# A change to a kernel

A Trainium2 kernel in raw Bass. Each change is traced through the code before it is run; then its result is given, and at the end why.

## The inputs

From the reference program:

~~~python
D_MODEL = 1024
BATCH = 1
SEQ = 512
DEPTH = 2
N_A_LAYERS = DEPTH // 2
N_B_LAYERS = DEPTH - N_A_LAYERS
EXPAND = 2
D_A = EXPAND * D_MODEL
POOL_WINDOWS = (2, 4, 8, 16)
N_POOL_GROUPS = len(POOL_WINDOWS)
POOL_GW = D_A // N_POOL_GROUPS
ATTN_PAIRS = ((128, 1), (512, 4), (2048, 16))
N_GROUPS = len(ATTN_PAIRS)
N_HEADS = 16
HEAD_DIM = D_MODEL // N_HEADS
D_B = N_HEADS * HEAD_DIM
BLK = 128
DN_ALPHA = (2 * DEPTH) ** 0.25
DN_BETA = (8 * DEPTH) ** -0.25
LN_EPS = 1e-5
NEG_INF = -1e30
DEPTH_2 = 1
MIX_W = 1024
CONV_K = 3
CONV_GROUPS = 8
HEAD_DIM_2 = 64
N_KV = 4
HPG = N_HEADS // N_KV
KV_W = N_KV * HEAD_DIM_2
L_CMP = 32
STRIDE_CMP = 16
CMP_HIDDEN = 128
L_SEL = 64
N_SEL_BLOCKS = 16
WINDOW = 512
Q_BLOCK = 16
CHUNK = 128
GM_GROUPS = 8
GM_GW = MIX_W // GM_GROUPS
N_BRANCH = 3
EPS = 1e-6
NEG = -1e30
A_OFF = 0
A_COLS = 4 * MIX_W
B_OFF = A_OFF + A_COLS
B_COLS = 2 * MIX_W + 6 * KV_W + 3 * N_HEADS
C_OFF = B_OFF + B_COLS
C_COLS = 3 * MIX_W
G_OFF = C_OFF + C_COLS
def setup_inputs(seed=0):
    out = dict(first_inputs(seed))
    for name, value in second_inputs(seed + 1).items():
        if name != "x":
            out[name + "_2"] = value
    for name, value in third_inputs(seed + 2).items():
        if name != "x":
            out[name + "_3"] = value
    return out
def setup_inputs(seed=0):
    import zlib
    import numpy as np
    out = dict(_drawn_inputs(seed))
    spreads = {}
    factors = {'norm2_w_3': 3.184}
    for name, (base, spread) in spreads.items():
        noise = np.random.default_rng([zlib.crc32(name.encode()), seed]).standard_normal(out[name].shape)
        drawn = base * np.exp(spread * noise) if base else spread * noise
        out[name] = __import__('jax').numpy.asarray(drawn.astype(out[name].dtype))
    for name, factor in factors.items():
        out[name] = (out[name] * factor).astype(out[name].dtype)
    return out
~~~

## The kernel

This version passes the check below. Parts that the changes do not touch are left out, as marked.

~~~python
import math
import numpy as np
import concourse.bass as bass
from concourse import mybir
from contextlib import ExitStack
F32 = mybir.dt.float32
F32R = mybir.dt.float32r
ACT = mybir.ActivationFunctionType
ALU = mybir.AluOpType
AX = mybir.AxisListType
P = 128
S = 512
D = 1024
KT = D // P
DEPTH = 2
ALPHA = (2 * DEPTH) ** 0.25
LN_EPS = 1e-5
EPS = 1e-6
NH, HD, NG = 16, 64, 3
RING = 8
# ... lines 21 to 26 left out
CTX = 256
CH = 128
LEVELS = 7
EARLY = 6
MOD_FIRST = 8
EARLY_G2 = 6
KEPT = 16
KEPT_FIRST = 20
# ... lines 35 to 46 left out
    at, out = 0, {}
# ... lines 48 to 55 left out
def hybrid_jobs():
    pre = [(n, i) for n in ("kc", "vc", "ks", "kw") for i in range(2)] + [("v", q) for q in range(4)]
# ... lines 58 to 60 left out
    slots = []
# ... lines 62 to 90 left out
def build(nc, d, out_t):
# ... lines 92 to 94 left out
    with ctx:
# ... lines 96 to 109 left out
        def sem(name):
            phase_sems.append(nc.alloc_semaphore(name=name))
            return phase_sems[-1]
# ... lines 113 to 128 left out
        psum = ctx.enter_context(nc.psum_tensor("psum", [P, 8, S], F32))
# ... lines 130 to 136 left out
        def tiles(t0, n):
            return arena[:, t0 * S:(t0 + n) * S].rearrange("p (k n) -> p k n", n=S)
# ... lines 139 to 143 left out
        mean_d = ccol("mean_d", 0, P)
        mean_h = ccol("mean_h", 0, P)
        w_in = [lasting(f"w_in{s}") for s in range(RING)]
        w_used = lasting("w_used")
# ... lines 148 to 152 left out
        bk_free = [lasting(f"bk_free{b}") for b in range(8)]
# ... lines 154 to 159 left out
        def bank_take(pe, b):
            if bk_uses[b]:
                pe.wait_ge(bk_free[b], bk_uses[b])
            bk_uses[b] += 1
        def stay_busy(pe, b, n):
            bank_take(pe, b)
            for i in range(n):
                last = nc.tensor.matmul(psum[:, b], mean_d, con[:, 0:S], start=True, stop=True)
            last.then_inc(bk_free[b], 1)
# ... lines 169 to 189 left out
        def keep_high(act, t, j, hi, hi_in, kept):
            act.wait_ge(w_in[t % RING], 16 * (t // RING + 1))
            if j >= len(hi):
                act.wait_ge(kept, 32 * (j - len(hi) + 1))
# ... lines 194 to 200 left out
        def keep_store(sp, t, j, hi, lo_in, kept, to):
            sp.wait_ge(lo_in, j + 1)
            sp.dma_start(half_store[to, 0], hi[j % len(hi)].bitcast(F32)).then_inc(kept, 16)
            sp.dma_start(half_store[to, 1], lo_part(t).bitcast(F32)).then_inc(kept, 16)
        def halve_tiles(pool, t0, n, by_act=()):
            highs = 0
            for t in range(t0, t0 + n):
                i = split_no[t]
                src = ring[:, t % RING * 1024:(t % RING + 1) * 1024]
# ... lines 210 to 212 left out
                else:
# ... lines 214 to 216 left out
                    if t == 0:
# ... lines 218 to 222 left out
                        nc.gpsimd.tensor_scalar(hi_part(t)[:, 256:], src[:, 256:], 1.0, 1.0, ALU.mult, ALU.mult)
                        pool.drain()
                        nc.gpsimd.tensor_tensor(lo_part(t)[:, 256:], src[:, 256:], hi_part(t)[:, 256:].bitcast(F32),
                                                ALU.subtract)
                        pool.drain().then_inc(w_split, 1)
                        continue
                    nc.gpsimd.tensor_scalar(hi_part(t), src, 1.0, 1.0, ALU.mult, ALU.mult)
                    pool.drain()
                nc.gpsimd.tensor_tensor(lo_part(t), src, hi_part(t).bitcast(F32), ALU.subtract)
                pool.drain().then_inc(w_split, 1)
        def parts_of(t, width=P):
            return (w.rearrange("p (b m) -> p b m", m=width) for w in (hi_part(t), lo_part(t)))
        def three(out, w_hi, w_lo, a_hi, a_lo, start, stop):
# ... lines 236 to 242 stand in the diff
                bank_take(pe, bank)
            for k in range(KT):
                if lo_sem is not None:
                    pe.wait_ge(lo_sem, k0 + k + 1)
                if kept is not None and k == KT - 1:
# ... lines 248 to 253 stand in the diff
            for t, bank in jobs:
                pe.wait_ge(w_split, split_no[t] + 1)
                bank_take(pe, bank)
                parts.append((bank, *parts_of(t)))
            for k in range(KT):
                pe.wait_ge(lo_sem, k + 1)
                for i, (bank, w_hi, w_lo) in enumerate(parts):
                    last = three(psum[:, bank], w_hi[:, k], w_lo[:, k], hi[k], lo[k], k == 0, k == KT - 1)
# ... lines 262 to 265 left out
        m2_row_in, m2_turned, c_in = lasting("m2_row_in"), lasting("m2_turned"), lasting("c_in")
        mod2 = small[:, 16:40].rearrange("p (m i) -> p m i", i=1)
        mod3 = small[:, 88:184].rearrange("p (m i) -> p m i", i=2)
        c2, c3 = (vecs[:, 256 * i:256 * (i + 1)].rearrange("p (k i) -> p k i", i=32) for i in range(2))
        b_ada = par[:, PCOL["b_ada"]:PCOL["b_ada"] + 24]
        def strip_product(vec, k, bank, w):
# ... lines 272 to 297 stand in the diff
                            pe.wait_ge(a_sem, KT)
                        w_hi, w_lo = parts_of(w0)
                        bank_take(pe, m % 4)
# ... lines 301 to 361 stand in the diff
                low(KT - 1)
# ... lines 363 to 391 stand in the diff
                t = t0 + q
                pe.wait_ge(w_in[t % RING], 16 * (t // RING + 1))
                for kk in range(2):
                    k = 2 * q + kk
                    last = strip_product(vec, k, bank, wide(t % RING)[:, kk])
                last.then_inc(w_used, 1)
        def mod_row(act, t0, row, bank, row_in):
            act.wait_ge(w_used, t0 + 4)
            nc.scalar.activation(row, psum[:, bank], ACT.Copy).then_inc(bk_free[bank], 1)
            act.drain().then_inc(row_in, 1)
        def mod_turn(pe, g, row, n_vec, bank, row_in, turned):
            pe.wait_ge(row_in, g + 1)
            bank_take(pe, bank)
            for m in range(4):
                last = nc.tensor.matmul(psum[:, bank, n_vec * m:n_vec * (m + 1)], row[:, m * P:(m + 1) * P],
                                        ccol("strips", 0, n_vec), start=True, stop=True)
            last.then_inc(turned, 1)
# ... lines 409 to 418 left out
        def mod_out(dve, g, dst, n_vec, bias, bank, turned):
# ... lines 420 to 425 left out
            last.then_inc(bk_free[bank], 1)
        def first_block(block):
# ... lines 428 to 449 left out
            O0 = Q0 + 56 + 4 * MOD_FIRST + KEPT_FIRST
# ... lines 451 to 524 left out
            def _(dve):
# ... lines 526 to 531 left out
                for k in range(KT):
                    dve.wait_ge(x_hi_in, k + 1)
                    nc.vector.tensor_tensor(x_lo[k], x_in[:, k], x_hi[k].bitcast(F32),
                                            ALU.subtract).then_inc(x_lo_in, 1)
                def low(o):
                    dve.wait_ge(p_hi_in, o + 1)
                    nc.vector.tensor_tensor(p_lo[o], pl[:, o], p_hi[o].bitcast(F32),
                                            ALU.subtract).then_inc(p_lo_in, 1)
                dve.wait_ge(con_got, 16)
                for o in range(16):
                    dve.wait_ge(u_in, o + 1)
                    g = o // 4
                    src = ubuf[o % 2]
                    u = src
                    for level in range(g + 1):
# ... lines 547 to 549 left out
                        src = dst
# ... lines 551 to 553 left out
                    nc.vector.scalar_tensor_tensor(pl[:, o], src[:, PADS:], 1.0 / WINDOWS[g],
                                                   u[:, PADS:], ALU.mult,
                                                   ALU.subtract).then_inc(u_free, 1)
# ... lines 557 to 591 left out
            def _(dve):
                def low(o):
                    dve.wait_ge(g_hi_in, o + 1)
                    nc.vector.tensor_tensor(g_lo[o], sg[:, o], g_hi[o].bitcast(F32),
                                            ALU.subtract).then_inc(g_lo_in, 1)
# ... lines 597 to 609 left out
            h_hi, h_lo = singles(32, 8), singles(40, 8)
            h_sem = residual_norm(block, W0, 2, g_hi, g_lo, g_lo_in, x_in, tiles(24, KT), h, h_hi, h_lo,
# ... lines 612 to 624 left out
            def _(pe):
                for i in range(6):
                    g = i % 3
                    for q in range(4):
# ... lines 629 to 631 left out
                        for kk in range(2):
# ... lines 633 to 635 left out
                            for j in range(4):
# ... lines 637 to 640 left out
                                a_hi, a_lo = h_hi[k][:, cols_], h_lo[k][:, cols_]
# ... lines 642 to 654 left out
            def _(act):
                for i in range(6):
                    act.wait_ge(w_used, V0 + 4 * i + 4)
                    if i == 0:
                        act.wait_ge(m2_turned, 2)
# ... lines 660 to 669 left out
            o_hi, o_lo = singles(11, KT), singles(63, KT)
            z_b = tiles(24, KT)
# ... lines 672 to 694 left out
            o_hi_in, o_lo_in = sem("a_o_hi_in"), sem("a_o_lo_in")
# ... lines 696 to 705 left out
            def evacuate(act, p, i):
# ... lines 707 to 710 left out
                else:
                    out, src = qk_tile(p % 2, i), psum[:, b]
                    if i != 3:
                        out, src = out.rearrange("p (r n) -> p r n", r=4), src.rearrange("p (n r) -> p r n", r=4)
                    nc.scalar.activation(out, src, ACT.Copy,
                                         scale=HD ** -0.5 if i < 3 else 1.0).then_inc(bk_free[b], 1)
# ... lines 717 to 737 left out
            def _(pe):
                def qk(n):
# ... lines 740 to 744 left out
                    rows, others = slice(off, off + HD), slice(HD - off, P - off)
# ... lines 746 to 750 left out
                    for c, to in enumerate(strips):
                        k0 = P * max(0, c - 1)
# ... lines 753 to 759 left out
                def output_begin(m):
                    pe.wait_ge(w_split, split_no[O0 + m] + 1)
                    w_hi, w_lo = parts_of(O0 + m)
                    bank_take(pe, 1)
                    for k in range(KT - 1):
                        if m == 0:
                            pe.wait_ge(o_lo_in, k + 1)
# ... lines 767 to 775 left out
                for n in range(NU):
# ... lines 777 to 789 left out
                    if filler(n) is not None:
                        f = 7 * p + n % UN
                        kept = (kept_in, 32 * (keeps.index(f) + 1)) if f in keeps else None
# ... lines 793 to 819 left out
            def _(dve):
# ... lines 821 to 849 left out
                def low(p):
                    dve.wait_ge(o_hi_in, p + 1)
                    nc.vector.tensor_tensor(o_lo[p], gated[:, p], o_hi[p].bitcast(F32),
                                            ALU.subtract).then_inc(o_lo_in, 1)
                def begun(m):
                    dve.wait_ge(w_used, O0 + m + 1)
                    nc.vector.scalar_tensor_tensor(z_b[:, m], h[:, m], ALPHA, psum[:, 1], ALU.mult,
                                                   ALU.add).then_inc(bk_free[1], 1)
# ... lines 858 to 873 left out
                for b in (0, 2, 3, 4, 5, 6, 7):
                    dve.sem_inc(bk_free[b], 1)
                low(PAIRS - 1)
            @block.scalar
            def _(act):
# ... lines 879 to 883 left out
                def high(p):
                    act.wait_ge(gate_done, p + 1)
                    nc.scalar.activation(o_hi[p], gated[:, p], ACT.Copy).then_inc(o_hi_in, 1)
# ... lines 887 to 890 left out
                for n in range(NU):
# ... lines 892 to 917 left out
                    if n in mod_steps:
# ... lines 919 to 922 left out
                            act.wait_ge(pv_done, 16)
                        mod_row(act, mod_at(g), mod_row_at(g), 1, m3_row_in)
                    if n in high_at:
                        high(high_at[n])
# ... lines 927 to 942 stand in the diff
            keep_before = {post[n]: j for j, n in enumerate(keep_at)}
            with_kept = []
            for job in post:
                if job in keep_before:
# ... lines 947 to 956 stand in the diff
                t += 4 if job[0] == "mod" else 1
            END = t
            P0 = at[post[0]]
            x = tiles(0, KT)
            h = tiles(16, KT)
            h_hi, h_lo = singles(8, KT), singles(16, KT)
# ... lines 963 to 965 left out
            rows2 = [tiles(60 + i, 1)[:, 0] for i in range(2)]
# ... lines 967 to 971 left out
            sq, st = tiles(62, 2), tiles(64, 2)
# ... lines 973 to 997 left out
            rooted_s, scaled_k = sem("h_root"), sem("h_scaled")
            h_hi_in, h_lo_in = sem("h_hi_in"), sem("h_lo_in")
# ... lines 1000 to 1003 left out
            ws = arena[:, 36 * S:38 * S].rearrange("p (g i) -> p g i", i=P)
            bank_of = {job: i % 4 for i, job in enumerate(pre[:8])}
            @block.sync
            def _(sp):
                sp.dma_start(tiles(46, 1)[:, 0, 0:KT * 48], d["w_gl"]).then_inc(gl_w_in, 16)
                for i in range(2):
                    sp.dma_start(stack[i][:, 4], d["pos"][:, i * HS:(i + 1) * HS]).then_inc(pos_in, 16)
                load_tiles(sp, T0 + RING, P0 - T0)
# ... lines 1012 to 1018 stand in the diff
                pool.dma_start(rel, d["rel"]).then_inc(rel_in, 16)
                pool.dma_start(cdist, d["cmp_dist"]).then_inc(rel_in, 16)
                for job in (pre + slots)[2:] + post[0:NHI]:
                    if job[0] != "mod":
                        halve_tiles(pool, at[job], 1)
            @block.tensor
            def _(pe):
                bank_take(pe, 4)
                for k in range(KT):
# ... lines 1028 to 1042 stand in the diff
                    w_hi, w_lo = parts_of(w, S)
                    for kk in range(2):
                        k = 2 * q + kk
                        for j in range(4):
# ... lines 1047 to 1049 left out
                            nc.tensor.matmul(psum[:, 4 + j], h_hi[k][:, cols_], w_hi[:, kk], start=(k == 0), stop=False)
                            nc.tensor.matmul(psum[:, 4 + j], h_lo[k][:, cols_], w_hi[:, kk], start=False, stop=False)
                            last = nc.tensor.matmul(psum[:, 4 + j], h_hi[k][:, cols_], w_lo[:, kk], start=False,
# ... lines 1053 to 1078 left out
                for k in range(KT):
                    cols_ = slice(48 * k, 48 * (k + 1))
                    last = three(psum[0:48, 3], wgl_hi[:, cols_], wgl_lo[:, cols_], h_hi[k], h_lo[k],
                                 k == 0, k == KT - 1)
                last.then_inc(gl_done, 1)
            @block.scalar
            def _(act):
                act.wait_ge(summed_k, KT)
# ... lines 1087 to 1102 stand in the diff
                        act.drain().then_inc(pt_in, 1)
                        continue
                    both, g = stack[i // 2], i % 2 * 2
                    by_step = psum[:, b].rearrange("p (j r t) -> p t r j", r=8, t=2)
                    for rows, to, t in ((slice(0, HD), spare[0:HD, i, 0:HS], 1), (slice(HD, P), spare[HD:P, i, 0:HS], 0),
                                        (slice(0, HD), both[0:HD, g], 0), (slice(HD, P), both[HD:P, g + 1], 1)):
                        last = nc.scalar.activation(to.rearrange("p (r j) -> p r j", r=8), by_step[rows, t], ACT.Copy)
                        if t == 0 and rows.start:
# ... lines 1111 to 1123 left out
                for i in range(2):
                    nc.scalar.activation(hid[i], psum[:, i, 0:4 * N_CMP], ACT.Silu,
                                         bias=hb[:, i:i + 1]).then_inc(bk_free[i], 1)
                act.drain().then_inc(hid_in, 1)
                act.wait_ge(w_used, at["q", 0] + 1)
                nc.scalar.activation(qt[:, 0], psum[:, 7], ACT.Copy, scale=HD ** -0.5).then_inc(bk_free[7], 1)
# ... lines 1130 to 1141 left out
            def _(dve):
                for g in (2, 3):
                    mod_out(dve, g, mod2_g, 1, b_ada, 4 + g, m2_turned)
                dve.drain()
                nc.vector.scalar_tensor_tensor(a_col, mod2[:, 8:16], 1.0,
                                               par[:, PCOL["g_pre"]:PCOL["g_pre"] + 8], ALU.add, ALU.mult)
                dve.drain().then_inc(mod_ok, 1)
                dve.wait_ge(rooted_s, 1)
                def low(k):
                    dve.wait_ge(h_hi_in, k + 1)
# ... lines 1152 to 1157 stand in the diff
                        low(k - 2)
                low(KT - 2)
                low(KT - 1)
                dve.sem_inc(bk_free[4], 1)
                for g in (4, 5):
                    mod_out(dve, g, mod2_g, 1, b_ada, 1 + g, m2_turned)
# ... lines 1164 to 1166 left out
                nc.vector.tensor_tensor(wgl_lo, wgl, wgl_hi.bitcast(F32), ALU.subtract).then_inc(wgl_lo_in, 1)
# ... lines 1168 to 1200 left out
            def _(pe):
                def qk(n):
                    p, off, i, g, head = unit(n)
                    w, rows, others = P * (i + 1), slice(off, off + HD), slice(HD - off, P - off)
# ... lines 1205 to 1274 left out
            def _(act):
                def exp(n):
# ... lines 1277 to 1279 left out
                    for c, (lo, hi) in enumerate(((0, N_CMP), (32, 32 + w), (32 + w, 32 + 2 * w))):
                        nc.scalar.activation(score[b][:, lo:hi], score[b][:, lo:hi], ACT.Exp,
                                             bias=nmax[b][:, c:c + 1], accum_out=rsum[b][:, c:c + 1])
                    act.drain().then_inc(exp_done, 1)
                def evacuate(job):
# ... lines 1285 to 1298 left out
                    elif kind == "q":
                        nc.scalar.activation(qt[:, m % 2], psum[:, 7], ACT.Copy, scale=HD ** -0.5).then_inc(bk_free[7], 1)
# ... lines 1301 to 1330 left out
                for n in range(NU):
# ... lines 1332 to 1349 left out
                    if n == NU - 1:
                        for b in (3, 4, 5):
                            act.sem_inc(bk_free[b], 1)
# ... lines 1353 to 1355 left out
            def _(dve):
                dve.wait_ge(rel_in, 32)
                def front(n):
# ... lines 1359 to 1368 left out
                    nc.vector.scalar_tensor_tensor(score[b][:, 0:N_CMP], cdist[:, N_CMP * i:N_CMP * (i + 1)],
                                                   slope, psum[:, 2, 0:N_CMP], ALU.mult,
                                                   ALU.add).then_inc(qk_free, 1)
# ... lines 1372 to 1466 left out
            gv_in, var_in, root_in, gv_ready = sem("p_gv_in"), sem("p_var_in"), sem("p_root_in"), sem("p_gv_ready")
# ... lines 1468 to 1490 left out
            def _(pe):
                def kept(job):
# ... lines 1493 to 2480 left out
        def recurrent_tail(block, mod, a2, head_done, out_done, b_in, y_hi_in, sig_b0, outputs, mean_square, squares,
# ... lines 2482 to 2488 left out
            TAPS = 31
# ... lines 2490 to 2495 left out
            PE_TAPS = 9
# ... lines 2497 to 2589 left out
            def _(act):
# ... lines 2591 to 2630 left out
                for k in range(KT):
# ... lines 2632 to 2634 left out
                    nc.scalar.activation(y_hi[k], cv[:, k], ACT.Silu, scale=pcol("cv_ln_w", k),
                                         bias=pcol("cv_ln_b", k))
                    nc.scalar.activation(cv[:, k], cv[:, k], ACT.Silu, scale=pcol("cv_ln_w", k),
                                         bias=pcol("cv_ln_b", k))
# ... lines 2639 to 2726 left out
            GW, GH = 64, 8
# ... lines 2728 to 2731 left out
            h_hi, h_lo = singles(16, KT), singles(8, KT)
# ... lines 2733 to 2746 left out
            def _(dve):
# ... lines 2748 to 2775 left out
                def low2(k):
                    dve.wait_ge(h_hi_in, k + 1)
                    nc.vector.scalar_tensor_tensor(h_lo[k], h2[:, k], mod[:, 24 + k, 0:1], h_hi[k].bitcast(F32),
                                                   ALU.add, ALU.subtract).then_inc(h_lo_in, 1)
# ... lines 2780 to 2784 left out
                dve.sem_inc(bk_free[7], 1)
# ... lines 2786 to 2788 left out
            def _(act):
# ... lines 2790 to 2795 left out
                for m in range(KT):
                    act.wait_ge(x_done, m + 1)
                    if m >= 3:
                        act.wait_ge(sq_added, m - 2)
                    nc.scalar.activation(sq2[:, m % 2] if m else st2[:, 1], x[:, m], ACT.Square).then_inc(sq_done, 1)
# ... lines 2801 to 2805 left out
                nc.scalar.activation(psum[:, 7], st2[:, 0], ACT.Exp, scale=-0.5).then_inc(root2, 1)
                for k in range(KT):
                    act.wait_ge(scaled2, k + 1)
                    nc.scalar.activation(h_hi[k], h2[:, k], ACT.Identity, bias=mod[:, 24 + k, 0:1]).then_inc(h_hi_in, 1)
            acc2 = [psum[:, 6], psum[:, 7]]
            pre = tiles(72, 2)
# ... lines 2812 to 2827 left out
            def _(act):
                act.wait_ge(grids_zero, 1)
                def gelu(f):
                    act.wait_ge(f_conv, f + 1)
                    nc.scalar.activation(ge[:, f % 2], pre[:, f % 2], ACT.Gelu,
                                         bias=pcol("ffn_b", f)).then_inc(f_gelu, 1)
# ... lines 2834 to 2857 left out
            def _(dve):
                def conv(f):
                    dve.wait_ge(u_in, f + 1)
                    for t in range(9):
                        src = grid[f % 3][:, t // 3:t // 3 + GH, t % 3:t % 3 + GW]
# ... lines 2863 to 2880 left out
                def low(f):
                    dve.wait_ge(gt_hi_in, f + 1)
                    nc.vector.tensor_tensor(t_lo[f], gt[:, f], t_hi[f].bitcast(F32),
                                            ALU.subtract).then_inc(gt_lo_in, 1)
# ... lines 2885 to 2890 left out
                dve.sem_inc(bk_free[6], 1)
                dve.sem_inc(bk_free[7], 1)
# ... lines 2893 to 2897 left out
            def _(pe):
# ... lines 2899 to 2916 left out
                nc.tensor.matmul(psum[:, 7], mean_d, sq3[:, (KT - 1) % 2], start=False, stop=True).then_inc(o_sum, 1)
            @block.vector
            def _(dve):
                for m in range(KT):
# ... lines 2921 to 2925 left out
                    nc.vector.scalar_tensor_tensor(x[:, m], psum[:, m % 4], mod[:, 40 + m, 0:1], x[:, m],
                                                   ALU.mult, ALU.add).then_inc(bk_free[m % 4], 1)
# ... lines 2928 to 2934 left out
            def _(act):
                for m in range(FT):
                    high_of(act, D0 + m)
                for m in range(KT):
# ... lines 2939 to 2941 left out
                    nc.scalar.activation(sq3[:, m % 2] if m else st3[:, 1], x[:, m], ACT.Square).then_inc(o_sq, 1)
# ... lines 2943 to 2948 left out
                nc.scalar.activation(st3[:, 1], st3[:, 0], ACT.Exp, scale=-0.5).then_inc(o_root, 1)
# ... lines 2950 to 2967 left out
        def recurrent_block(block, n_lo_in, kept_in):
            hn = tiles(8, KT)
            mod = small[:, 88:184].rearrange("p (m i) -> p m i", i=2)
# ... lines 2971 to 2973 left out
        block = next_block()
        norm_sems = first_block(block)
        block, n_lo_in, kept_in = hybrid_block(block, *norm_sems)
# ... lines 2977 to 2995 left out
def host(inp):
    a = {k: np.asarray(v) for k, v in inp.items()}
    pair = np.stack([blocks(a["w_in_a"][0][:, :2048]), blocks(a["w_in_a"][0][:, 2048:])], axis=1)
    ws = [pair.reshape(-1, P, 1024)]
    g = a["w_grp_a"][0].reshape(4, 4, P, 4, P).transpose(0, 3, 1, 2, 4).reshape(8, 8, P, P)
    ws += [g.transpose(0, 2, 1, 3).reshape(8, P, 1024), blocks(a["w_out_a"][0])]
    mod = wide_blocks(a["w_mod_3"][0])
    wb, wk = a["w_in_b"][0], a["w_kv"]
    ws += [wide_blocks(wk[:, 3072 + 1024 * i + at:3072 + 1024 * i + at + 512]) for at in (0, 512) for i in range(3)]
    kept = blocks(np.concatenate([a["w_in_3"][0][:, i * D + m * P:i * D + (m + 1) * P] for m in range(KT)
# ... lines 3006 to 3009 left out
        at = P * pr
# ... lines 3011 to 3020 left out
    ada = wide_blocks(a["w_ada_2"][0])
    out_b = blocks(a["w_out_b"][0])
    ws = ws[:3] + [ada[0:8]] + ws[3:] + [out_b[:EARLY], a["w_out_b"][0][None, 7 * P:], out_b[EARLY:], ada[8:16]]
# ... lines 3024 to 3029 left out
    kept = np.concatenate([a["w_in_3"][0][:, i * D + m * P:i * D + (m + 1) * P] for m in range(KT) for i in (0, 4)],
# ... lines 3031 to 3034 left out
    kind = {"kc": blocks(w[:, kv:kv + 256]), "vc": blocks(w[:, kv + 256:kv + 512]),
# ... lines 3036 to 3041 left out
            "br1": blocks(a["w_br_2"][0, 1][perm]), "br2": blocks(a["w_br_2"][0, 2]),
            "gv": wide_blocks(w[:, c0 + D:c0 + 2 * D]), "u": blocks(w[:, c0:c0 + D]), "keep": blocks(kept),
            "gz": blocks(w[:, c0 + 2 * D:c0 + 3 * D]), "o": blocks(a["w_out_2"][0])}
    pre, slots, post = hybrid_jobs()
# ... lines 3046 to 3053 stand in the diff
        "w_gl": gl.reshape(KT, P, 48).transpose(1, 0, 2).reshape(P, -1),
        "w_ck1": a["w_ck1_2"][0], "w_cv1": a["w_cv1_2"][0],
        "w_c2": np.concatenate([a["w_ck2_2"][0], a["w_cv2_2"][0]], axis=1),
# ... lines 3057 to 3068 left out
    part = [w[:, i * D:(i + 1) * D] for i in range(9)]
# ... lines 3070 to 3072 left out
    kind = {"g": blocks(part[7]), "y": blocks(a["w_hg_out_3"][0]), "a": blocks(part[5]), "b": blocks(part[6]),
            "c": blocks(part[8])}
# ... lines 3075 to 3139 left out
~~~

## The check

Each version is built for the chip and then run in the instruction-level simulator with its race detector on. The run must end, and the outputs must be finite and agree with the reference within bounds. A version can fail by a data race, a semaphore race, a deadlock, NaN or inf, wrong values, a read of memory that it has not written, or a refusal by the build. The simulator fills memory that was never written with NaN and refuses most reads of bytes that still belong to an earlier tile.

## Change 1, to the kernel above

~~~diff
--- before.py
+++ after.py
@@ -236,7 +236,7 @@
             nc.tensor.matmul(out, w_hi, a_hi, start=start, stop=False)
             nc.tensor.matmul(out, w_hi, a_lo, start=False, stop=False)
             return nc.tensor.matmul(out, w_lo, a_hi, start=False, stop=stop)
-        def tile_columns(pe, t, bank, hi, lo, k0=0, n_k=KT, lo_sem=None, kept=None):
+        def tile_columns(pe, t, bank, hi, lo, k0=0, n_k=KT, lo_sem=None, kept=None, midway=None):
             pe.wait_ge(w_split, split_no[t] + 1)
             w_hi, w_lo = parts_of(t)
             if k0 == 0:
@@ -248,6 +248,8 @@
                     pe.wait_ge(*kept)
                 last = three(psum[:, bank], w_hi[:, k], w_lo[:, k], hi[k0 + k], lo[k0 + k],
                              k0 + k == 0, k0 + k == n_k - 1)
+                if midway is not None and k == 3:
+                    midway()
             last.then_inc(w_used, 1 if kept is None else 2)
         def tiles_together(pe, jobs, hi, lo, lo_sem):
             parts = []
@@ -272,26 +274,42 @@
             s = slice(32 * (k % 4), 32 * (k % 4) + 32)
             return nc.tensor.matmul(psum[s, bank], vec[:, k], w, start=(k < 4), stop=(k >= 4), skip_group_check=True)
         def residual_norm(block, w0, per_out, a_hi, a_lo, a_sem, resid, z, h, h_hi, h_lo, sq0, scale_of,
-                          bias_of, name, rows, begun=0, then=None):
-            sq, st = tiles(sq0, 2), tiles(sq0 + 2, 2)
+                          bias_of, name, rows, begun=0, square_next=None):
+            st = tiles(sq0 + 2, 2)
+            sq = [tiles(t, 1)[:, 0] for t in (50, 51, 52, 53, sq0, sq0 + 1)]
+            sq_sum, shift_sq = (tiles(t, 1)[:, 0] for t in (54, 55))
+            HELD = 4
             n_w = 1 + KT - begun if begun else KT * per_out
             t_mod = w0 + n_w
-            rest_done, z_added = sem(name + "rest_done"), sem(name + "z_added")
+            second_bank = 4 if square_next is None else 2
+            rest_done, held_in, late_in = sem(name + "rest_done"), sem(name + "held"), sem(name + "late")
+            sq_added, sq_total = sem(name + "sq_added"), sem(name + "sq_total")
+            centre_in, shift_in, shift_sq_in = sem(name + "centre"), sem(name + "shift"), sem(name + "shift_sq")
+            power_in, var_in = sem(name + "power"), sem(name + "var")
+            centred, squared = sem(name + "centred"), sem(name + "squared")
+            rooted_s, scaled_k = sem(name + "rooted"), sem(name + "scaled")
+            h_hi_in, h_lo_in, h_in = sem(name + "h_hi"), sem(name + "h_lo"), sem(name + "h")
+            last_shifts = []
             def tiles_used(m):
                 return w0 + (1 + max(0, m + 1 - begun) if begun else (m + 1) * per_out)
-            z_done, centred, squared = sem(name + "z_done"), sem(name + "centred"), sem(name + "squared")
-            mean_done, summed_k = sem(name + "mean_done"), sem(name + "summed")
-            rooted_s, scaled_k = sem(name + "rooted"), sem(name + "scaled")
-            h_hi_in, h_lo_in = sem(name + "h_hi"), sem(name + "h_lo")
             @block.sync
             def _(sp):
                 load_tiles(sp, w0 + RING, n_w + 8)
             @block.gpsimd
             def _(pool):
                 halve_tiles(pool, w0, n_w)
+                for k in range(1, KT - 1):
+                    pool.wait_ge(squared, k + 1)
+                    nc.gpsimd.tensor_tensor(sq_sum, sq[0] if k == 1 else sq_sum, sq[k % 6], ALU.add)
+                    pool.drain().then_inc(sq_added if k < KT - 2 else sq_total, 1)
             @block.tensor
             def _(pe):
+                def held_mean():
+                    bank_take(pe, 4)
+                    pe.wait_ge(held_in, 1)
+                    nc.tensor.matmul(psum[:, 4], mean_d, st[:, 1], start=True, stop=True).then_inc(centre_in, 1)
                 for m in range(KT):
+                    midway = held_mean if m == KT - 2 else None
                     if m < begun:
                         if m == 0:
                             pe.wait_ge(w_split, split_no[w0] + 1)
@@ -301,61 +319,92 @@
                         three(psum[:, m % 4], w_hi[:, m], w_lo[:, m], a_hi[KT - 1], a_lo[KT - 1], True,
                               True).then_inc(rest_done if m < begun - 1 else w_used, 1)
                     elif begun:
-                        tile_columns(pe, w0 + 1 + m - begun, m % 4, a_hi, a_lo)
+                        tile_columns(pe, w0 + 1 + m - begun, m % 4, a_hi, a_lo, midway=midway)
                     else:
                         for part in range(per_out):
                             tile_columns(pe, w0 + m * per_out + part, m % 4, a_hi, a_lo, part * KT,
-                                         per_out * KT, a_sem if m == 0 else None)
-                bank_take(pe, 4)
-                pe.wait_ge(z_added, 1)
-                nc.tensor.matmul(psum[:, 4], mean_d, st[:, 1], start=True, stop=False)
-                pe.wait_ge(z_done, KT)
-                nc.tensor.matmul(psum[:, 4], mean_d, z[:, KT - 1], start=False, stop=True).then_inc(mean_done, 1)
+                                         per_out * KT, a_sem if m == 0 else None,
+                                         midway=midway if part == 0 else None)
+                bank_take(pe, 7)
+                pe.wait_ge(late_in, 1)
+                nc.tensor.matmul(psum[:, 7], mean_d, st[:, 1], start=True, stop=False)
+                pe.wait_ge(centred, KT)
+                nc.tensor.matmul(psum[:, 7], mean_d, z[:, KT - 1], start=False, stop=True).then_inc(shift_in, 1)
+                bank_take(pe, 5)
+                pe.wait_ge(sq_total, 1)
+                nc.tensor.matmul(psum[:, 5], mean_d, sq_sum, start=True, stop=False)
+                pe.wait_ge(squared, KT)
+                nc.tensor.matmul(psum[:, 5], mean_d, sq[(KT - 1) % 6], start=False, stop=True).then_inc(power_in, 1)
                 pe.wait_ge(c_in, 1)
                 mod_group(pe, t_mod, c2, 6)
-                bank_take(pe, 5)
-                for k in range(KT):
-                    pe.wait_ge(squared, k + 1)
-                    nc.tensor.matmul(psum[:, 5], mean_d, sq[:, k % 2], start=(k == 0),
-                                     stop=(k == KT - 1)).then_inc(summed_k, 1)
-                mod_group(pe, t_mod + 4, c2, 7)
-                if then is not None:
-                    mod_group(pe, t_mod + 8, c2, 0)
-                else:
-                    stay_busy(pe, 0, 4)
+                mod_group(pe, t_mod + 4, c2, second_bank)
+                if square_next is None:
+                    stay_busy(pe, 0, 1)
             @block.vector
             def _(dve):
-                for m in range(KT):
+                def finish(m):
+                    if begun and m < begun - 1:
+                        dve.wait_ge(rest_done, m + 1)
+                    else:
+                        dve.wait_ge(w_used, tiles_used(m))
                     if m < begun:
-                        if m < begun - 1:
-                            dve.wait_ge(rest_done, m + 1)
-                        else:
-                            dve.wait_ge(w_used, tiles_used(m))
                         nc.vector.tensor_tensor(z[:, m], z[:, m], psum[:, m % 4], ALU.add).then_inc(bk_free[m % 4], 1)
                     else:
-                        dve.wait_ge(w_used, tiles_used(m))
                         nc.vector.scalar_tensor_tensor(z[:, m], resid[:, m], ALPHA, psum[:, m % 4],
                                                        ALU.mult, ALU.add).then_inc(bk_free[m % 4], 1)
-                    dve.drain().then_inc(z_done, 1)
-                    if 1 <= m < KT - 1:
-                        nc.vector.tensor_tensor(st[:, 1], st[:, 1] if m > 1 else z[:, 0], z[:, m], ALU.add)
-                        dve.drain()
-                    if m == KT - 2:
-                        dve.sem_inc(z_added, 1)
-                dve.wait_ge(mean_done, 1)
-                for k in range(KT):
-                    nc.vector.tensor_tensor(z[:, k], z[:, k], psum[:, 4], ALU.subtract).then_inc(centred, 1)
-                dve.drain().then_inc(bk_free[4], 1)
-                dve.wait_ge(rooted_s, 1)
+                def centre(k):
+                    nc.vector.scalar_tensor_tensor(z[:, k], psum[:, 4], -KT / HELD, z[:, k], ALU.mult,
+                                                   ALU.add).then_inc(centred, 1)
+                def unshift(k):
+                    nc.vector.tensor_tensor(z[:, k], z[:, k], psum[:, 7], ALU.subtract)
+                def scale(k):
+                    nc.vector.scalar_tensor_tensor(z[:, k], z[:, k], scale_of(k), psum[:, 5], ALU.mult,
+                                                   ALU.mult).then_inc(scaled_k, 1)
                 def low(k):
                     if h_lo is None:
                         return
                     dve.wait_ge(h_hi_in, k + 1)
                     nc.vector.tensor_tensor(h_lo[k], h[:, k], h_hi[k].bitcast(F32),
                                             ALU.subtract).then_inc(h_lo_in, 1)
+                finish(0)
+                for m in range(1, HELD):
+                    finish(m)
+                    dve.drain()
+                    nc.vector.tensor_tensor(st[:, 1], st[:, 1] if m > 1 else z[:, 0], z[:, m], ALU.add)
+                dve.drain().then_inc(held_in, 1)
+                for m in range(HELD, KT - 2):
+                    finish(m)
+                dve.drain()
+                dve.wait_ge(centre_in, 1)
+                for k in range(KT - 2):
+                    centre(k)
+                finish(KT - 2)
+                dve.drain()
+                centre(KT - 2)
+                nc.vector.tensor_tensor(st[:, 1], z[:, HELD], z[:, HELD + 1], ALU.add)
+                nc.vector.scalar_tensor_tensor(z[:, KT - 1], psum[:, 4], -KT / (HELD * ALPHA), resid[:, KT - 1],
+                                               ALU.mult, ALU.add).then_inc(bk_free[4], 1)
+                dve.drain()
+                nc.vector.tensor_tensor(st[:, 1], st[:, 1], z[:, KT - 2], ALU.add).then_inc(late_in, 1)
+                dve.wait_ge(w_used, tiles_used(KT - 1))
+                nc.vector.scalar_tensor_tensor(z[:, KT - 1], z[:, KT - 1], ALPHA, psum[:, (KT - 1) % 4],
+                                               ALU.mult, ALU.add).then_inc(centred, 1)
+                dve.drain().then_inc(bk_free[(KT - 1) % 4], 1)
+                dve.wait_ge(squared, KT)
+                dve.wait_ge(shift_sq_in, 1)
+                unshift(0)
+                dve.wait_ge(power_in, 1)
+                nc.vector.tensor_tensor(psum[:, 5], psum[:, 5], shift_sq, ALU.subtract).then_inc(var_in, 1)
+                for k in (1, 2, 3):
+                    unshift(k)
+                dve.drain()
+                dve.wait_ge(rooted_s, 1)
                 for k in range(KT):
-                    nc.vector.scalar_tensor_tensor(z[:, k], z[:, k], scale_of(k), psum[:, 5], ALU.mult,
-                                                   ALU.mult).then_inc(scaled_k, 1)
+                    if k == KT // 2:
+                        dve.drain().then_inc(bk_free[7], 1)
+                    scale(k)
+                    if k + 4 < KT:
+                        unshift(k + 4)
                     if k >= 2:
                         low(k - 2)
                 low(KT - 2)
@@ -363,29 +412,38 @@
                 dve.sem_inc(bk_free[5], 1)
             @block.scalar
             def _(act):
+                def shifted(k):
+                    nc.scalar.activation(h[:, k], z[:, k], ACT.Identity, bias=bias_of(k)).then_inc(h_in, 1)
                 nc.scalar.preload_act_table_set(LN_EXP)
                 for k in range(KT):
                     act.wait_ge(centred, k + 1)
-                    if k >= 2:
-                        act.wait_ge(summed_k, k - 1)
-                    nc.scalar.activation(sq[:, k % 2], z[:, k], ACT.Square).then_inc(squared, 1)
-                act.wait_ge(summed_k, KT)
+                    if k >= 6:
+                        act.wait_ge(sq_added, k - 5)
+                    nc.scalar.activation(sq[k % 6], z[:, k], ACT.Square).then_inc(squared, 1)
+                act.wait_ge(shift_in, 1)
+                nc.scalar.activation(shift_sq, psum[:, 7], ACT.Square).then_inc(shift_sq_in, 1)
+                act.wait_ge(var_in, 1)
                 nc.scalar.activation(st[:, 0], psum[:, 5], ACT.Ln, bias=ccol("eps_ln"))
                 act.drain()
                 nc.scalar.activation(psum[:, 5], st[:, 0], ACT.Exp, scale=-0.5).then_inc(rooted_s, 1)
                 mod_row(act, t_mod, rows[0], 6, m2_row_in)
-                for k in range(KT):
-                    act.wait_ge(scaled_k, k + 1)
-                    if h_hi is not None:
+                if square_next is None:
+                    for k in range(KT):
+                        act.wait_ge(scaled_k, k + 1)
                         nc.scalar.activation(h_hi[k], z[:, k], ACT.Identity, bias=bias_of(k))
-                    nc.scalar.activation(h[:, k], z[:, k], ACT.Identity, bias=bias_of(k))
-                    act.drain().then_inc(h_hi_in, 1)
-                    if then is not None:
-                        then(act, k)
-                mod_row(act, t_mod + 4, rows[1], 7, m2_row_in)
-                if then is not None:
-                    mod_row(act, t_mod + 8, rows[2], 0, m2_row_in)
-            return h_lo_in
+                        nc.scalar.activation(h[:, k], z[:, k], ACT.Identity, bias=bias_of(k))
+                        act.drain().then_inc(h_hi_in, 1)
+                    mod_row(act, t_mod + 4, rows[1], second_bank, m2_row_in)
+                else:
+                    for k in range(KT):
+                        act.wait_ge(scaled_k, k + 1)
+                        square_next(act, k, z[:, k], bias_of(k))
+                        if k == 1:
+                            mod_row(act, t_mod + 4, rows[1], second_bank, m2_row_in)
+                        if k >= 2 and k < KT - 1:
+                            shifted(k - 2)
+                    last_shifts.append((h_in, shifted))
+            return h_lo_in if square_next is None else last_shifts[0]
         def mod_group(pe, t0, vec, bank):
             bank_take(pe, bank)
             for q in range(4):
@@ -927,16 +985,16 @@
                 high(PAIRS - 1)
             pre_squared, pre_summed = sem("h_sq"), sem("h_sum")
             pre_sq = tiles(62, 2)
-            def pre_square(act, k):
+            def pre_square(act, k, src, bias):
                 if k >= 2:
                     act.wait_ge(pre_summed, k - 1)
-                nc.scalar.activation(pre_sq[:, k % 2], h[:, k], ACT.Square).then_inc(pre_squared, 1)
-            residual_norm(block, O0 + EARLY, 1, o_hi, o_lo, o_lo_in, h, z_b, h, None, None, 56,
+                nc.scalar.activation(pre_sq[:, k % 2], src, ACT.Square, bias=bias).then_inc(pre_squared, 1)
+            x_in_place, shifted = residual_norm(block, O0 + EARLY, 1, o_hi, o_lo, o_lo_in, h, z_b, h, None, None, 56,
                           lambda k: pcol("ln_g", 8 + k), lambda k: pcol("ln_b", 8 + k), "l2_",
-                          [tiles(i, 1)[:, 0] for i in (48, 49, 60)], EARLY, pre_square)
+                          [tiles(i, 1)[:, 0] for i in (48, 49)], EARLY, pre_square)
             w_at[0] = O0 + 17
-            return pre_squared, pre_summed
-        def hybrid_block(block, squared, summed_k):
+            return pre_squared, pre_summed, x_in_place, shifted
+        def hybrid_block(block, squared, summed_k, x_in_place, shifted):
             T0 = w_at[0]
             pre, slots, post = hybrid_jobs()
             keep_at = [5 + 27 * j // 8 for j in range(KEPT)]
@@ -947,10 +1005,13 @@
                     with_kept.append(("keep", keep_before[job]))
                 with_kept.append(job)
             jobs = pre + slots + with_kept
-            at, t = {}, T0 + 8
+            at, t = {}, T0 + 4
+            LAST_G = T0 + 6
             for job in jobs:
                 if job is None:
                     continue
+                if t == LAST_G:
+                    t += 4
                 at[job] = t
                 if job[0] not in ("mod", "keep"):
                     to_split(t, 1)
@@ -1012,7 +1073,7 @@
             @block.gpsimd
             def _(pool):
                 halve_tiles(pool, at[pre[0]], 2)
-                pool.wait_ge(squared, KT)
+                pool.wait_ge(x_in_place, KT)
                 for i, name in enumerate(("w_ck1", "w_cv1")):
                     pool.dma_start(w1[i], d[name].rearrange("(l d) m -> d l m", d=P)).then_inc(w1_in, 16)
                 pool.dma_start(w2, d["w_c2"]).then_inc(w2_in, 16)
@@ -1028,15 +1089,18 @@
                     pe.wait_ge(squared, k + 1)
                     nc.tensor.matmul(psum[:, 4], mean_d, sq[:, k % 2], start=(k == 0),
                                      stop=(k == KT - 1)).then_inc(summed_k, 1)
-                for g in (2, 3):
-                    mod_turn(pe, g, tiles(46 + g, 1)[:, 0], 1, 4 + g, m2_row_in, m2_turned)
-                mod_group(pe, T0 + 4, c2, 5)
-                stay_busy(pe, 3, 3)
+                    if k == 3:
+                        for g in (2, 3):
+                            mod_turn(pe, g, tiles(46 + g, 1)[:, 0], 1, 4 + g, m2_row_in, m2_turned)
+                mod_group(pe, T0, c2, 0)
+                stay_busy(pe, 3, 2)
                 tiles_together(pe, [(at[job], bank_of[job]) for job in pre[:2]], h_hi, h_lo, h_lo_in)
-                for g in (4, 5):
-                    mod_turn(pe, g, rows2[g - 4], 1, 1 + g, m2_row_in, m2_turned)
-                for job in pre[2:8]:
+                mod_group(pe, LAST_G, c2, 5)
+                for i, job in enumerate(pre[2:8]):
                     tile_columns(pe, at[job], bank_of[job], h_hi, h_lo)
+                    if i == 0:
+                        for g in (4, 5):
+                            mod_turn(pe, g, rows2[g - 4], 1, 1 + g, m2_row_in, m2_turned)
                 for q in range(4):
                     w = at["v", q]
                     pe.wait_ge(w_split, split_no[w] + 1)
@@ -1087,16 +1151,19 @@
                 nc.scalar.activation(st[:, 0], psum[:, 4], ACT.Ln, bias=ccol("eps"))
                 act.drain()
                 nc.scalar.activation(psum[:, 4], st[:, 0], ACT.Exp, scale=-0.5).then_inc(rooted_s, 1)
+                mod_row(act, T0, rows2[0], 0, m2_row_in)
                 act.wait_ge(mod_ok, 1)
                 for k in range(KT):
                     act.wait_ge(scaled_k, k + 1)
                     nc.scalar.activation(h_hi[k], h[:, k], ACT.Identity, bias=mod2[:, k:k + 1]).then_inc(h_hi_in, 1)
-                mod_row(act, T0 + 4, rows2[1], 5, m2_row_in)
+                    if k < 3:
+                        shifted(5 + k)
+                mod_row(act, LAST_G, rows2[1], 5, m2_row_in)
                 act.wait_ge(gl_w_in, 16)
                 nc.scalar.activation(wgl_hi, wgl, ACT.Copy).then_inc(wgl_hi_in, 1)
                 for i, job in enumerate(pre[:8]):
                     b = bank_of[job]
-                    act.wait_ge(w_used, max(at[job], T0 + 1) + 1)
+                    act.wait_ge(w_used, at[job] + 1)
                     if i >= 4:
                         nc.scalar.activation((ks if i < 6 else kw)[:, i % 2], psum[:, b],
                                              ACT.Copy).then_inc(bk_free[b], 1)
@@ -1152,6 +1219,8 @@
                     nc.vector.scalar_tensor_tensor(h_lo[k], h[:, k], mod2[:, k:k + 1], h_hi[k].bitcast(F32),
                                                    ALU.add, ALU.subtract).then_inc(h_lo_in, 1)
                 for k in range(KT):
+                    if k >= 5:
+                        dve.wait_ge(x_in_place, k + 1)
                     nc.vector.scalar_tensor_tensor(h[:, k], x[:, k], a_col[:, k:k + 1], psum[:, 4], ALU.mult,
                                                    ALU.mult).then_inc(scaled_k, 1)
                     if k >= 2:
@@ -3046,8 +3115,8 @@
     with_kept = list(post)
     for j in reversed(range(KEPT)):
         with_kept.insert(5 + 27 * j // 8, ("keep", j))
-    ws = [ada[16:24]] + [mod[4 * m:4 * m + 4] if c == "mod" else kind[c][m:m + 1]
-                         for c, m in pre + slots + with_kept]
+    ws = [mod[4 * m:4 * m + 4] if c == "mod" else kind[c][m:m + 1] for c, m in pre + slots + with_kept]
+    ws = [ada[16:20]] + ws[:2] + [ada[20:24]] + ws[2:]
     gl = w[:, kv + 1536 + D:c0]
     second = ws
     extra = {
~~~

### Trace

1. Hunks in order.
- `tile_columns`: new `midway` callback after k == 3.
- `residual_norm` head: `sq` becomes tiles 50–53, sq0, sq0+1; `sq_sum`, `shift_sq` are tiles 54, 55; new semaphores; `second_bank` 4 or 2.
- Pool sums squares. PE: `held_mean` in bank 4, shift in bank 7, power in bank 5, mod groups in 6 and `second_bank`.
- DVE: centring from 4 tiles, `unshift`, variance written to bank 5.
- ACT: six square slots, `shift_sq`, deferred `shifted`.
- `pre_square` reads z plus bias. `hybrid_block`: jobs start at T0+4, `LAST_G`, banks 0 and 5, new waits on `x_in_place`. The host reorders the tiles.

2. Arithmetic. Bank 4 holds the sum of four tiles over D. Times KT/HELD = 2 this is their mean c. `z[7] = (resid - c/ALPHA)*ALPHA + psum` is centred as well. Centred tiles 0–3 sum to zero mean, so the shift is the `mean_d` product over tiles 4, 5, 6 (in `st[:, 1]`) and 7. Variance is power − shift². `begun` = 6, so m = 7 uses `resid` in both calls. The formula is right.

3. PE/DVE progress. `held_mean` runs inside m = 6 after `bank_take(2)`, which needs finish(2), and waits on `held_in`, which needs finish(0..3). All of those PE tiles come earlier. DVE finish(4), finish(5), `centre_in`, centre(0..5), finish(6): no cycle. `st[:, 1]` is rewritten after `centre_in`, which the reading matmul increments. `centred` counts 7 centres plus the last, 8 in all. The final write of `st[:, 1]` carries `late_in`.

4. DVE neighbours. finish(m) is drained before each add; the adds are separated by the next drain. centre(6), the z4+z5 add and the z7 write are followed by `dve.drain()` before the add of z6. The z7 first write is drained before its second op. `unshift(0)` waits `squared` ≥ 8, so ACT has read all z. PE's read of z7 is covered through `shift_in` → `shift_sq_in`. unshift(0..3) are drained before scale(0..3); unshift(4..7) follow k = 0..3 and are drained at k == 4. `bk_free[7]` is raised once, there.

5. PSUM sharing. Bank 7: ACT reads it before `shift_sq_in`, DVE afterwards. Bank 5: PE → `power_in` → DVE → `var_in` → ACT → `rooted_s` → DVE. Bank 4: freed by DVE's last read; the first call then retakes it as `second_bank`, and `mod_row` frees it. Bank 3 is freed by the drain. Takes and frees pair one to one.

6. Square slots. Pool k = 1..6: `sq_added` rises for k = 1..5 and `sq_total` at k = 6. ACT k = 6 writes sq[0] after `sq_added` ≥ 1 (Pool read sq0, sq1). ACT k = 7 writes sq[1] after ≥ 2. Pool k = 6 reads sq[0] after `squared` ≥ 7. PE reads sq[1] after `squared` ≥ 8. These close. Pool's `halve_tiles` finishes first and depends only on PE progress through m = 7, which does not need Pool's sums.

7. Tiles 50–55. The printed users in the second call include `o_hi` 11–18, `o_lo` 63–70, `z_b` 24–31, rows 48, 49 and sq0 = 56. None overlaps. The first call's `rows`, `g_hi` and `g_lo` locations, and `hi_part`/`lo_part`, are left out.

8. `w_used` numbering. n_w = 1+8−6 = 3, w0 = O0+6, t_mod = O0+9, two groups end at O0+17 = T0, matching `w_at[0]`. Before the change the third group covered O0+17..20 = T0..T0+3; now the hybrid's `mod_group(T0)` does. Jobs: pre0 = T0+4, pre1 = T0+5, t == T0+6 skips to T0+10. The host gives ada[16:20], two tiles, ada[20:24], the rest. The PE order is the same. The ring loads of T0..T0+7 come from `load_tiles(w0+8, 11)`, up to O0+24 = T0+7.

9. Deferred x. In the second call h is both resid and output; the hybrid reads `x = tiles(0, KT)`. `shifted(k-2)` runs for k = 2..6, giving tiles 0..4 and `h_in` = 5. `shifted(5..7)` run in the hybrid ACT loop after `scaled_k` ≥ 1, 2, 3. DVE waits `x_in_place` ≥ 6, 7, 8 at k = 5, 6, 7. ACT's trips k = 0..2 need only DVE's k = 0..2, so no cycle.

10. Who orders DVE's reads of x[0..4] after `shifted(0..4)`? DVE has no `x_in_place` wait for k < 5. It waits `rooted_s`, raised by ACT's Exp. Between shifted(4) and that Exp stand `pre_square(7)`, the Ln and `act.drain()`. The drain waits for ACT to go idle, so the writes have landed. Closed by that drain.

11. Source of the deferred reads. `shifted(5..7)` read `z_b[5..7]`, tiles 29–31. Hybrid writers printed: `h` 16–23; `h_hi, h_lo = singles(8, KT), singles(16, KT)` give `h_lo` at 16 and `h_hi` at 8 in the units of `singles`, whose definition is left out. `h_lo` read alongside `h` at the same number suggests a separate or differently scaled region, or an op in place. Pool's `w1` loads now wait `x_in_place` ≥ 8, which covers tiles that overlay z. SP's `w_gl` load goes to tile 46 and `stack[i][:, 4]` has a location left out. Tile 46 is not touched by the norm; `mod_turn` reads 48, 49. The SP loads are unchanged and z was already live at that point in the passing order.

12. Moved `mod_turn` for g = 2, 3 at k == 3. It waits `m2_row_in` ≥ 3, 4. Rows[0] is written before the square loop, rows[1] after k == 1, which waits `w_used` ≥ t_mod+8, reached by PE before the hybrid sums. ACT k = 2 waits `pre_summed` ≥ 1, k = 5 waits ≥ 4 (PE k = 3, before the turn). No cycle. Bank 6 is freed by `mod_row`; bank 7 by the drain at DVE k == 4, which needs no ACT progress past `rooted_s` since `h_lo` is None. These banks differ from the open group in bank 4. Bank 4's take needs DVE's free from step 5.

13. Banks 0 and 5 in the hybrid. `mod_group(T0)` takes 0; ACT's `mod_row` frees it after Exp; `tiles_together` retakes it. `mod_row` waits `w_used` ≥ T0+4, which PE reaches without ACT. `mod_group(LAST_G)` takes bank 5 after `dve.sem_inc(bk_free[5], 1)`; the scale reads there are long complete through `scaled_k` → squares → PE. ACT's `mod_row(LAST_G)` waits T0+10, then evacuates job 0 (bank 0). PE's pre[2] uses bank 2, freed by the second `mod_row`, then turns g = 4, 5 (rows count 5, 6; banks 5, 6). pre[3] uses bank 3, freed by `stay_busy`. pre[4] needs bank 0, evacuated at T0+5. Whether `tiles_together` adds 2 is left out; the removed `max(..., T0+1)` had no effect.

14. Semaphore increments. `w_used` comes from PE matmuls, which complete in order. `h_in` has only ACT increments, `centred` only DVE's. `squared` slots `pre_sq` keep their `pre_summed` wait.

15. Weighing. No printed line shows a certain fault. The riskiest new access is the late read of z_b[5..7] and write of x[5..7], closed by the `x_in_place` waits on DVE and Pool. Unseen overlaps on tiles 50–55 or 29–31 remain possible as a race. The forecast is a pass.

Verdict before the run: it passes the check (chance of passing: 62 in 100).

### Result

The version passed the check.

## Why change 1 passed

A near version failed with a data race:

~~~text
PsumBankConflict: PSUM bank conflict (core 0): DVE READ(psum) and the earlier Activation READ(psum) both use PSUM bank 7, partitions 0-31, and nothing orders them: the earlier instruction is Activation instruction #83 and engine DVE is only synchronized with Activation instructions through #82.
Prior Instruction I-2770 : ACT Activation wait:S[l1_shift]>=1 out=[dt.float32@arena_set+28160:[[43008, 128], [1, 512]]] in=[dt.float32@psum_set+3584:[[4096, 128], [1, 512]], 0, 1, 0] func=ActivationFunctionType.Square  update:S[l1_shift_sq]++1
[cut]
~~~

From that version to this one:

~~~diff
--- before.py
+++ after.py
@@ -391,13 +391,11 @@
                                                ALU.mult, ALU.add).then_inc(centred, 1)
                 dve.drain().then_inc(bk_free[(KT - 1) % 4], 1)
-                dve.wait_ge(shift_in, 1)
                 dve.wait_ge(squared, KT)
+                dve.wait_ge(shift_sq_in, 1)
                 unshift(0)
-                unshift(1)
                 dve.wait_ge(power_in, 1)
-                dve.wait_ge(shift_sq_in, 1)
                 nc.vector.tensor_tensor(psum[:, 5], psum[:, 5], shift_sq, ALU.subtract).then_inc(var_in, 1)
-                unshift(2)
-                unshift(3)
+                for k in (1, 2, 3):
+                    unshift(k)
                 dve.drain()
                 dve.wait_ge(rooted_s, 1)
~~~

The most exposed place was PSUM bank 7, where the change puts the shift and has two engines read it. ACT reads it in `nc.scalar.activation(shift_sq, psum[:, 7], ACT.Square).then_inc(shift_sq_in, 1)`, and DVE reads it in every `unshift(k)`. The deciding rule comes from the Trainium skill, PSUM — Partial Sum Buffer: two engines on one bank and quadrant at once raise a collision, reads against reads included, and colliding readers can get wrong data.

The line that keeps it right is `dve.wait_ge(shift_sq_in, 1)` in front of `unshift(0)`. The increment is attached to ACT's Square, so it fires on completion, and all eight DVE reads of bank 7 follow it.

In the near version, `unshift(0)` and `unshift(1)` waited only on `shift_in` and `squared` ≥ 8; the `shift_sq_in` wait came after them. PE's `shift_in` released ACT and DVE together. The message matches: I-2770 is the Square that waits on `l1_shift` and updates `l1_shift_sq`, reading offset 3584 = 7 × 512, which is bank 7. DVE was synchronized only through ACT #82, likely the last z Square, while this one is #83. The DVE reader is likely `unshift(0)`; the message does not name it. Message and skill page agree. The chip was not run.

The trace in hindsight. Step 5 decided it: "Bank 7: ACT reads it before `shift_sq_in`, DVE afterwards". Step 15 ranked the late `z_b` reads as riskiest instead.

Step 11's "z was already live at that point in the passing order" holds on the printed lines: the hybrid's first SP loads wait on none of the norm's semaphores, so they were not ordered after the old reads of z either. What the step leaves unsaid is that the old code finished reading z inside `residual_norm`, while reads of tiles 29–31 (`shifted(5..7)`) now extend into the hybrid's ACT code.

Steps 7, 11 and 13 rested on left-out lines: the first call's tile locations, `singles`, `stack` and the increment in `tiles_together`. Step 11's "suggests a separate or differently scaled region" was a guess. The pass settles, for the simulator, the doubts over tiles 50–55, tiles 29–31 and the `w_used` count.

To carry over. When a change gives one PSUM bank and quadrant a reader on ScalarE and a reader on VectorE, check that the second is ordered after the first reader's completion, not merely after the matmul that filled the bank. Two reads released by the same producer semaphore can still collide.
